# A change to a kernel

A Trainium2 kernel in raw Bass. Each change is traced through the code before it is run; then its result is given, and at the end why.

## The inputs

From the reference program:

~~~python
D_MODEL = 1024
BATCH = 1
SEQ = 256
DEPTH = 2
CHUNK = 64
N_MIXERS = 2
N_ATTN_LAYERS = (DEPTH + 1) // 2
N_REC_LAYERS = DEPTH // 2
N_HEADS = 16
HEAD_DIM = D_MODEL // N_HEADS
LEFT_CHUNKS = 8
BAND_CHUNKS = LEFT_CHUNKS + 1
BAND = BAND_CHUNKS * CHUNK
MAX_REL_DIST = 128
N_REL = 2 * MAX_REL_DIST + 1
NEG_INF = -1e30
D_RNN = D_MODEL
N_RG_BLOCKS = 8
RG_BLOCK = D_RNN // N_RG_BLOCKS
CONV_WIDTH = 4
RG_C = 8.0
D_FF = 4 * D_MODEL
RMS_EPS = 1e-6
N_A = DEPTH // 2
N_B = DEPTH - N_A
PLE_DIM = 256
RWKV_HEAD = 64
RWKV_HEADS = D_MODEL // RWKV_HEAD
DECAY_LORA = 64
ICLR_LORA = 64
GN_EPS = 64e-5
DIFF_HEAD = 64
DIFF_HEADS = D_MODEL // (2 * DIFF_HEAD)
ROPE_DIMS = DIFF_HEAD // 4
ROPE_THETA = 500000.0
Q_BLOCK = 128
NORM_EPS = 1e-6
SUBLN_EPS = 1e-5
_drawn_inputs = setup_inputs
def setup_inputs(seed=0):
    out = dict(first_inputs(seed))
    for name, value in second_inputs(seed + 1).items():
        if name != "x":
            out[name + "_2"] = value
    return out
def setup_inputs(seed=0):
    import zlib
    import numpy as np
    out = dict(_drawn_inputs(seed))
    spreads = {}
    factors = {'rec_b_ga': 8.0,
     'rec_b_gx': 8.0,
     'norm_post_2': 3.445,
     'a_lnx_g_2': 4.387,
     'a_lnx_b_2': 3.594,
     'kv_norm_2': 4.99,
     'b_subln_2': 6.981,
     'ple_norm_2': 3.707}
    for name, (base, spread) in spreads.items():
        noise = np.random.default_rng([zlib.crc32(name.encode()), seed]).standard_normal(out[name].shape)
        drawn = base * np.exp(spread * noise) if base else spread * noise
        out[name] = jnp.asarray(drawn.astype(out[name].dtype))
    for name, factor in factors.items():
        out[name] = (out[name] * factor).astype(out[name].dtype)
    return out
~~~

## The kernel

This version passes the check below. Parts that the changes do not touch are left out, as marked.

~~~python
from contextlib import ExitStack
import numpy as np
import concourse.bass as bass
from concourse import mybir
ALU = mybir.AluOpType
ACT = mybir.ActivationFunctionType
F32 = mybir.dt.float32
F32R = mybir.dt.float32r
AX = mybir.AxisListType
P = 128
SEQ, D = 256, 1024
NT, KT = SEQ // P, D // P
HALF = 512
HEADS, HD = 16, 64
EPS = 1e-6
PIECE = 1024
RING = 8
W_QKV, W_O, W_MLP0, W_REC, W_RO, W_MLP1 = 0, 6, 8, 24, 29, 31
W_RKVG, W_OUT_A, W_PLE0, W_KVQG, W_OUT_B, W_PLE1, W_TILES = 47, 55, 57, 60, 68, 70, 73
REC = ["x0", "x1", "x2", "x3", "x4", "x5", "g0", "x6", "x7", "g1", "y0", "y1", "g2", "g3", "y2", "y3", "y4", "y5", "y6", "y7"]
# ... lines 21 to 26 stand in the diff
    SPLITS.append(SPLITS[-1] + (_m not in PLAIN_PIECES))
COLS = ["norm_mix0", "norm_mix1", "norm_mlp0", "norm_mlp1", "b_in_x", "b_in_y", "conv_w0", "conv_w1", "conv_w2",
        "conv_w3", "conv_b", "b_ga", "b_gx", "a_param", "norm_pre0", "norm_pre1", "kv_norm",
        "mu0", "mu1", "mu2", "mu3", "mu4", "mu5"]
ROWS = ["b_o", "norm_final", "w0", "a0", "k_k", "k_a", "r_k", "lnx_g", "lnx_b", "norm_post0", "ple_norm0",
# ... lines 32 to 65 left out
def build(nc, x, w, cols, rows, consts, relt, lora1, lora2, pT, lam, out):
    with ExitStack() as ctx:
        def sb(name, shape):
            return ctx.enter_context(nc.sbuf_tensor(name, shape, F32))
        def sem(name):
            return ctx.enter_context(nc.semaphore(name))
        ring = sb("ring", [P, RING, PIECE])
# ... lines 73 to 82 left out
        psum = ctx.enter_context(nc.psum_tensor("psum", [P, 8, HALF], F32))
# ... lines 84 to 86 left out
        ident = C("ident")
        def c8(name):
            return col[:, COLS.index(name), :]
# ... lines 90 to 95 left out
        def view(off, *dims):
            n = int(np.prod(dims))
            assert off + n <= ARENA, (off, dims)
            return shaped(arena[:, off:off + n], dims)
# ... lines 100 to 104 left out
        def high(m, *dims):
            return shaped(high_r[:, PIECE * (m % RING):PIECE * (m % RING + 1)], dims)
        def read(v):
            return v.bitcast(F32)
        def low(m, *dims):
            return shaped(ring_r[:, m % RING, :], dims)
# ... lines 111 to 115 left out
        S = 2048
        high_r = place_r("high_r", 12 * S, RING * PIECE)
        piece_landed = [sem(f"piece_landed{i}") for i in range(RING)]
        high_made, low_made, piece_used = sem("high_made"), sem("low_made"), sem("piece_used")
# ... lines 120 to 123 left out
        stat_sum, stat_var, stat_root, rstd_ready = sem("stat_sum"), sem("stat_var"), sem("stat_root"), sem("rstd_ready")
        h_ready = sem("h_ready")
        tp_filled = sem("tp_filled")
        tp_act, tp_dve = sem("tp_act"), sem("tp_dve")
        out_stored = sem("out_stored")
        N_STATS = 12
        ss, var, root, rstd = little(2 * N_STATS), little(2 * N_STATS), little(2 * N_STATS), little(2 * N_STATS)
# ... lines 131 to 133 left out
        BANK_OF, ACT_BANKS, DVE_BANKS, PREVIOUS, _last = [], [0], [0], [], {}
# ... lines 135 to 142 left out
        def bank_out(eng, g):
            if ACT_BANKS[g + 1]:
                eng.wait_ge(tp_act, ACT_BANKS[g + 1])
            if DVE_BANKS[g + 1]:
                eng.wait_ge(tp_dve, DVE_BANKS[g + 1])
        def pe_transposes(pe, inst, src, ready=None):
            for b in range(4):
                if ready is not None:
                    ready(b)
                g = 4 * inst + b
                if PREVIOUS[g] is not None:
                    bank_out(pe, PREVIOUS[g])
                for j in range(2):
                    for t in range(NT):
                        ins = nc.tensor.transpose(psum[:, BANK_OF[g], (2 * j + t) * P:(2 * j + t + 1) * P],
                                                  src[:, t, (2 * b + j) * P:(2 * b + j + 1) * P], ident)
                ins.then_inc(tp_filled, 1)
# ... lines 160 to 178 left out
        def evacuate(eng, inst, b, dst, gain=None):
# ... lines 180 to 193 left out
            ins.then_inc(tp_act if on_act else tp_dve, 1)
        def evacuate_high(act, inst, *pairs, between=None):
            for b in range(4):
                g = 4 * inst + b
                act.wait_ge(tp_filled, g + 1)
                for dst, gain in pairs:
                    if gain is None:
                        ins = nc.scalar.copy(dst[:, 2 * b:2 * b + 2, :], filling(g))
                    else:
                        for j in range(2):
                            k = 2 * b + j
                            ins = nc.scalar.activation(dst[:, k, :], filling(g)[:, j, :], ACT.Copy, scale=gain[:, k:k + 1])
                ins.then_inc(tp_act, 1)
                if between is not None:
                    between(b)
        def evacuate_low(dve, inst, *triples):
            for b in range(4):
                g = 4 * inst + b
                dve.wait_ge(tp_act, ACT_BANKS[g + 1])
                for hi, dst, gain in triples:
                    if gain is None:
                        u = slice(2 * b, 2 * b + 2)
                        ins = nc.vector.tensor_tensor(dst[:, u, :], filling(g), read(hi[:, u, :]), ALU.subtract)
                    else:
                        for j in range(2):
                            k = 2 * b + j
                            ins = nc.vector.scalar_tensor_tensor(out=dst[:, k, :], in0=filling(g)[:, j, :],
                                                                 scalar=gain[:, k:k + 1], in1=read(hi[:, k, :]),
                                                                 op0=ALU.mult, op1=ALU.subtract)
                ins.then_inc(tp_dve, 1)
# ... lines 224 to 230 stand in the diff
            sem(n) for n in ("sc_done", "sc_read", "mx_ready", "exp_done", "pt_filled", "pt_copied", "pv_done", "o_ready"))
        bias_ready = [sem(f"bias_ready{i}") for i in range(2)]
        z_relu, zz_ready, z_high, z_low = sem("z_relu"), sem("zz_ready"), sem("z_high"), sem("z_low")
        mask_set = sem("mask_set")
        x_read, y_read, xc_ready, gates_read, og_high, og_low = (
            sem(n) for n in ("x_read", "y_read", "xc_ready", "gates_read", "og_high", "og_low"))
        scan_done, cb_ready = sem("scan_done"), sem("cb_ready")
        xn_ready, pad_zero, decay_ready, decay_part, m2_ready, m_ready, g_ready = (
            sem(n) for n in ("xn_ready", "pad_zero", "decay_ready", "decay_part", "m2_ready", "m_ready", "g_ready"))
        lor_landed, lam_landed = sem("lor_landed"), sem("lam_landed")
        mix_ready, lora_filled, lora_out, lora2_filled, lora2_read, sig_ready, cum_filled, cum_prev, decays, last_filled, last_read = (
            sem(n) for n in ("mix_ready", "lora_filled", "lora_out", "lora2_filled", "lora2_read", "sig_ready",
                             "cum_filled", "cum_prev", "decays", "last_filled", "last_read"))
        proj_act, proj_dve, kk_raw, kk_sq, kk_var, kk_root, kk_unit, k_ready, beta_kap, khat, bonus = (
            sem(n) for n in ("proj_act", "proj_dve", "kk_raw", "kk_sq", "kk_var", "kk_root", "kk_unit", "k_ready",
                             "beta_kap", "khat", "bonus"))
        hg_ready, h_tile0 = sem("hg_ready"), sem("h_tile0")
        part_sq, part_gain, h_half, gate_gain = sem("part_sq"), sem("part_gain"), sem("h_half"), sem("gate_gain")
        core_filled, core_dve, core_act, core_pool = ([sem(f"{n}{b}") for b in range(2)] for n in
                                                      ("core_filled", "core_dve", "core_act", "core_pool"))
        state_filled, state_ready, ys_filled, y_sq, y_var, y_root, y_ready, bv_ready, y_cent = (
            sem(n) for n in ("state_filled", "state_ready", "ys_filled", "y_sq", "y_var", "y_root", "y_ready",
# ... lines 253 to 262 stand in the diff
        on = view(5 * S, NT, D)
        bias = view(6 * S, HEADS, 384)
        sbuf_s = view(9 * S, 3, 384)
        sbuf_pt = view(9 * S + 1152, 2, 384)
        XT = 30720
        XH, XL, XBH, XBL = (shaped(place_r(name, at * S, S), (KT, SEQ)) for name, at in
                            (("x_high", 10), ("x_low", 11), ("xb_high", 6), ("xb_low", 7)))
        xT2, xTb2 = (XH, XL), (XBH, XBL)
# ... lines 271 to 275 left out
        QKV = [(qn, 0), (kn, 0), (vn, 0), (qn, 1), (kn, 1), (vn, 1)]
        QKV_BANK = [0, 2, 0, 2, 0, 0]
        O_BANK = [2, 3, 0, 1]
# ... lines 279 to 284 left out
        def used_piece(eng, m):
            eng.wait_ge(piece_used, m + 1)
        def used(eng, n):
            used_piece(eng, 4 * n + 3)
        def piece_ready(pe, m):
            if m in PLAIN_PIECES:
                pe.wait_ge(piece_landed[m % RING], 16 * (m // RING + 1))
            else:
                pe.wait_ge(low_made, SPLITS[m] + 1)
        def parts(lhs, rhs):
            return ((lhs[0], rhs[0]), (lhs[0], rhs[1]), (lhs[1], rhs[0]))
        def transposed(pe, inst):
            return lambda i: bank_out(pe, 4 * inst + i)
        def pe_piece(pe, n, i, bank, lhs):
            m = 4 * n + i
            for t in range(NT):
                tt = slice(t * P, (t + 1) * P)
                for j in range(2):
                    k = 2 * i + j
                    if n in PLAIN:
                        pairs = ((lhs[:, k, tt], raw(m, 2, HALF)[:, j, :]),)
                    else:
                        pairs = parts([x_[:, k, tt] for x_ in lhs], (high(m, 2, HALF)[:, j, :], low(m, 2, HALF)[:, j, :]))
                    for q, (a, b) in enumerate(pairs):
# ... lines 309 to 314 stand in the diff
                if ready is not None:
                    ready(i)
                if i == 0 and banks_free is not None:
                    banks_free(pe, c)
                pe_piece(pe, n, i, 2 * (c % 2), lhs)
        def pe_linear(pe, first, chunks, lhs, banks_free=None, ready=None):
            for c in range(chunks):
                pe_chunk(pe, first + c, c, lhs, banks_free, ready if c == 0 else None)
        def pe_feature_tile(pe, m, out, ready=None):
# ... lines 324 to 329 left out
            ins.then_inc(piece_used, 1)
# ... lines 331 to 354 left out
        U = [view(WORK + 4096 * b, GR, 5, HD) for b in range(2)]
        OFF = [view(WORK + 4096 * b + 2560, 2, GR, HD) for b in range(2)]
        WU = [view(WORK + 4096 * b + 2560, GR, P) for b in range(2)]
        XX = [view(WORK + 4096 * b + 3584, GR, HD) for b in range(2)]
        HF = KT // 2
        Sg = [[None] + [view(at + 256 * g, HF, 64) for g in range(3)] for at in (WORK + 8192, WORK)]
        stmp = [view(at + 768, HF, 64) for at in (WORK + 8192, WORK)]
        STATE_BANK, YS_BANKS = [3, 4], [(3, 7), (5, 6)]
        xg = view(9 * S, KT, SEQ)
        bonus_v = row[:, 0:2, :]
        bon = little(32).rearrange("p (t h) -> p t h", t=NT)
# ... lines 366 to 374 stand in the diff
        mixture = {"k": xm[0], "w": view(4 * S, KT, SEQ), "a": view(5 * S, KT, SEQ), "v": xm[0], "r": xm[1], "g": xg}
        hg = view(2 * S, NT, D)
        DVE_AT = {s_: i for i, s_ in enumerate(["x0", "x1", 1, 2, 3, 4, 5, 6, 7, 8, 9, 10, 11])}
        ACT_AT = {s_: i for i, s_ in enumerate([2, 3, 4, 6, 8, 10, 11])}
        PE_AT = {s_: i for i, s_ in enumerate(["x0", "x1"] + list(range(1, 12)))}
# ... lines 380 to 392 left out
        KVQG = [(kD, 0), (qD, 0), (vD, 0), (kD, 1), (qD, 1), (vD, 1), (gD, 0), (gD, 1)]
        KVQG_BANK = [0, 2, 0, 2, 0, 0, 0, 0]
# ... lines 395 to 412 left out
        def project_act(act, c):
            dst, half = QKV[c]
            used(act, W_QKV + c)
            nc.scalar.activation(dst[:, 0, half * HALF:(half + 1) * HALF], psum[:, QKV_BANK[c], :], ACT.Copy,
                                 scale=rstd[:, 0:1]).then_inc(qkv_act, 1)
        def project_dve(dve, c):
            dst, half = QKV[c]
# ... lines 420 to 457 left out
        def head_outputs(dve, settle, g):
# ... lines 459 to 461 left out
            dst = on[:, :, 4 * g * HD:(4 * g + 4) * HD].rearrange("p t (h d) -> p h t d", d=HD)
            src = psum[:, O_BANK[g], :].rearrange("p (h t d) -> p h t d", t=NT, d=HD)
            nc.vector.tensor_tensor(dst, src, rsum[:, 4 * g:4 * g + 4, :].unsqueeze(3).broadcast_to([P, 4, NT, HD]),
                                    ALU.mult).then_inc(o_ready, 1)
        def mlp_dve(dve, settle, m, i):
# ... lines 467 to 480 left out
            for t in range(NT):
# ... lines 482 to 490 left out
                ins.then_inc(h_tile0 if t == 0 else h_ready, 1)
        def mlp_pe(pe, m, inst):
            for kind, c in mlp_order():
                for f in range(4):
# ... lines 495 to 499 left out
                    else:
# ... lines 501 to 512 left out
                        ins.then_inc(piece_used, 1)
# ... lines 514 to 523 left out
        def _(sp):
            sp.dma_start(h[:, :, :], x.rearrange("(t p) d -> p t d", p=P)).then_inc(x_landed, 16)
            sp.dma_start(ident, consts[:, 0:P]).then_inc(par_landed, 16)
            sp.dma_start(col[:, :, :], cols).then_inc(par_landed, 16)
            for m in range(4 * W_TILES):
                if m in (8, 12):
                    half = slice(8 * (m == 12), 8 * (m == 12) + 8)
# ... lines 531 to 543 stand in the diff
            def low_until(until):
                for m in range(made[0], until):
                    if m not in PLAIN_PIECES:
                        pool.wait_ge(high_made, SPLITS[m] + 1)
# ... lines 548 to 553 left out
            def load_row(r):
                pool.dma_start(row[:, r % 5, :], bass.AP(rows.tensor, r * D, [[0, P], [1, D]])).then_inc(row_landed[r % 5], 16)
# ... lines 556 to 567 left out
            pool.wait_ge(h_ready, 3)
# ... lines 569 to 649 left out
            pool.dma_start(pT_sb, pT[:, 1]).then_inc(lor_landed, 16)
            low_until(4 * W_TILES)
        @block.scalar
        def _(act):
            engines["act"] = act
            steps = [0]
            def settle(ins):
                steps[0] += 1
                ins.then_inc(act_step, 1)
                act.wait_ge(act_step, steps[0])
            def moments(i, src=h, tiles_ready=None):
                for t in range(NT):
                    if tiles_ready is not None:
# ... lines 663 to 669 stand in the diff
            def split_until(until):
                for m in range(made[0], min(until, LAST)):
                    if m not in PLAIN_PIECES:
                        act.wait_ge(piece_landed[m % RING], 16 * (m // RING + 1))
                        if m >= RING:
                            used_piece(act, m - RING)
                        nc.scalar.copy(high(m), raw(m)).then_inc(high_made, 1)
                made[0] = max(made[0], until)
            def split_for(n):
                split_until(4 * n + 4 + AHEAD)
# ... lines 680 to 684 left out
            act.wait_ge(rstd_ready, 1)
# ... lines 686 to 695 left out
            act.wait_ge(h_ready, 1)
# ... lines 697 to 699 left out
            nc.scalar.activation(spt[1], spt[0], ACT.Exp, scale=-1.0).then_inc(decay_part, 1)
# ... lines 701 to 707 left out
            def conv_start(i):
                used_piece(act, REC_AT[f"x{2 * i + 1}"])
                for j in range(2):
                    f = 2 * i + j
                    nc.scalar.activation(xb[:, f, 3:], psum[:, i, j * SEQ:(j + 1) * SEQ], ACT.Identity, bias=c8("b_in_x")[:, f:f + 1])
                    ins = nc.scalar.activation(xc[:, f, :], psum[:, i, j * SEQ:(j + 1) * SEQ], ACT.Identity, bias=cb[:, f:f + 1],
                                               scale=c8("conv_w3")[:, f:f + 1])
# ... lines 715 to 747 left out
            for q in range(2):
                act.wait_ge(m2_ready, q + 1)
                nc.scalar.activation(th[:, 4 * q:4 * q + 4, :], th[:, 4 * q:4 * q + 4, :], ACT.Sqrt,
                                     scale=0.25).then_inc(m_ready, 1)
# ... lines 752 to 784 left out
            def pair_out(c):
                return psum[:, 2 * (c % 2):2 * (c % 2) + 2, :]
# ... lines 787 to 829 left out
            def y_deviation(half):
                act.wait_ge(y_var, half + 1)
                u = slice(8 * half, 8 * half + 8)
                nc.scalar.activation(rt_y[:, :, u], vr_y[:, :, u], ACT.Sqrt).then_inc(y_root, 1)
# ... lines 834 to 864 left out
            y_square(1)
            y_deviation(1)
            for j in range(2):
# ... lines 868 to 912 stand in the diff
                hl, bank = slice(j * HALF, (j + 1) * HALF), KVQG_BANK[c]
                if c < 6:
                    ins = nc.scalar.activation(dst[:, 0, hl], psum[:, bank, :], ACT.Copy, scale=rstd[:, 16:17])
# ... lines 916 to 925 left out
            def heads_square(g):
                act.wait_ge(pv_done, HEADS + 4 * g + 4)
                dst = oD2[:, :, g * HALF:(g + 1) * HALF].rearrange("p t (h d) -> p h t d", d=P)
                src = psum[:, 2:4, :].rearrange("p b (h t d) -> p (b h) t d", h=2, t=NT)
                nc.scalar.activation(dst, src, ACT.Square).then_inc(o_sq, 1)
            def heads_root(g):
                act.wait_ge(o_var, g + 1)
                u = slice(4 * g, 4 * g + 4)
                nc.scalar.activation(rt_y[:, :, u], vr_y[:, :, u], ACT.Sqrt).then_inc(o_root, 1)
            for hh in range(HEADS + 2):
# ... lines 936 to 964 left out
                if hh >= 3 and hh % 2 == 1:
                    g = (hh - 3) // 2
                    act.wait_ge(pt_filled, HEADS + g + 1)
                    if g >= 2:
                        act.wait_ge(pv_done, HEADS + g - 1)
                    nc.scalar.copy(pt2[:, g % 2, :], psum[:, 6 + g % 2, 0:384]).then_inc(pt_copied, 1)
# ... lines 971 to 978 stand in the diff
            steps = [0]
            def settle(ins):
                steps[0] += 1
# ... lines 982 to 993 stand in the diff
                    for t in range(NT):
                        part = h[:, t, c * HALF:(c + 1) * HALF]
                        ins = nc.vector.tensor_tensor(part, psum[:, 2 * (c % 2) + t, :], part, ALU.add)
                    ins.then_inc(h_half if c == 0 else h_ready, 1)
# ... lines 998 to 1055 left out
            def row_of(name):
                r = ROWS.index(name)
                dve.wait_ge(row_landed[r % 5], 16 * (r // 5 + 1))
                return row[:, r % 5, :]
# ... lines 1060 to 1216 left out
            def next_state(half, g):
                dve.wait_ge(state_filled, 2 * half + g)
                src = psum[:, STATE_BANK[half], 256 * (g - 1):256 * g].rearrange("p (f n) -> p f n", f=HF)
                settle(nc.vector.tensor_tensor(stmp[half], src, MN[:, half * HF:(half + 1) * HF, N_OF[g], :], ALU.add))
                nc.vector.tensor_tensor(Sg[half][g + 1], stmp[half], pcg(half, g), ALU.mult).then_inc(state_ready, 1)
            def take_outputs(half, par):
                dve.wait_ge(ys_filled, half + 1)
                for t, r_ in ((0, slice(64, P)), (1, slice(0, P))):
                    part = yN[r_, t, half * HALF:(half + 1) * HALF].rearrange("p (f c d) -> p f c d", c=2, d=HD)[:, :, par]
                    src = psum[r_, YS_BANKS[half][par], 256 * t:256 * t + 256].rearrange("p (f d) -> p f d", f=HF)
# ... lines 1227 to 1250 left out
            for pp in range(GROUPS):
                for s_ in ("x0", "x1", 1, 2, 3, 4, 5, 6, 7, 8, 9, 10, 11):
                    for b in range(2):
# ... lines 1254 to 1275 left out
                        elif s_ == 1:
                            src = psum[:, B:B + 4:2, 0:256].rearrange("p h (q n) -> p h q n", q=4)
# ... lines 1278 to 1314 left out
            rescale(1)
            weight_bias(1)
            for j in range(2):
# ... lines 1318 to 1367 stand in the diff
            nc.vector.tensor_reduce(lams, lamp, AX.X, ALU.add).then_inc(lam_sum, 1)
            rms(8)
            dve.wait_ge(lam_exp, 1)
            settle(nc.vector.tensor_tensor(nlam, lame[:, 1:2], lame[:, 0:1], ALU.subtract))
            nc.vector.tensor_scalar(nlam, nlam, -LAM0, None, ALU.add).then_inc(lam_done, 1)
            def kvqg_dve(c):
                dst, j = KVQG[c]
# ... lines 1375 to 1387 left out
            def heads_norm(g):
# ... lines 1389 to 1391 left out
                dst = oD[:, :, hl].rearrange("p t (h d) -> p h t d", d=P)
                src = psum[:, 2:4, :].rearrange("p b (h t d) -> p (b h) t d", h=2, t=NT)
                per_head = rs_y[:, :, u].rearrange("p t h -> p h t").unsqueeze(3).broadcast_to([P, 4, NT, P])
                nc.vector.tensor_tensor(dst, src, per_head, ALU.mult).then_inc(o_taken, 1)
                dve.wait_ge(o_taken, g + 1)
# ... lines 1397 to 1401 left out
            for hh in range(HEADS + 1):
# ... lines 1403 to 1412 left out
                if hh >= 2 and hh % 2 == 0:
# ... lines 1414 to 1417 left out
                    nc.vector.reciprocal(rd[g % 2], sums[:, 2 * g:2 * g + 2, :]).then_inc(rd_ready, 1)
# ... lines 1419 to 1426 left out
                    heads_norm(0)
            heads_gate(0)
            heads_var(1)
# ... lines 1430 to 1438 stand in the diff
            pe.wait_ge(x_landed, 16)
            pe_transposes(pe, T_H0, h)
            def qkv_out(n):
# ... lines 1442 to 1595 left out
                    ins = nc.tensor.matmul(psum[:, 4, 4 * f + 2 * t:4 * f + 2 * t + 2], Pd[:, t, f * P:(f + 1) * P], C("last"),
                                           start=True, stop=True)
# ... lines 1598 to 1765 left out
            gate_piece(0, 0)
            state_step(1, 2)
            gate_piece(0, 1)
# ... lines 1769 to 1804 stand in the diff
                if i == 1:
                    pe.wait_ge(roped, 1)
                    for b in range(2):
# ... lines 1808 to 1812 left out
            for hh in range(HEADS + 5):
# ... lines 1814 to 1833 left out
                if hh == 14:
                    kvqg_out(6)
                    pe.wait_ge(o_taken, 1)
# ... lines 1837 to 1845 left out
                if 3 <= hh < HEADS + 3 and hh % 2 == 1:
# ... lines 1847 to 1849 left out
                        pe.wait_ge(pt_copied, HEADS + g - 1)
                    for j in range(3):
                        ins = nc.tensor.transpose(psum[:, 6 + g % 2, j * P:(j + 1) * P], sd[:, (2 * g) % 4, j * P:(j + 1) * P], ident)
# ... lines 1853 to 1859 stand in the diff
    tiles = []
    def cols_tile(wm, c):
        tiles.append(wm[:, c * HALF:(c + 1) * HALF].reshape(KT, P, HALF).transpose(1, 0, 2).reshape(P, 4096))
# ... lines 1863 to 1890 left out
    gates = np.stack([f(n)[0].reshape(4, 2, P, P) for n in ("rec_w_ga", "rec_w_gx")], 1)
    both = np.stack([gates, gates], 1).transpose(4, 0, 1, 2, 3, 5).reshape(P, 4096)
# ... lines 1893 to 1947 left out
~~~

## The check

Each version is built for the chip and then run in the instruction-level simulator with its race detector on. The run must end, and the outputs must be finite and agree with the reference within bounds. A version can fail by a data race, a semaphore race, a deadlock, NaN or inf, wrong values, a read of memory that it has not written, or a refusal by the build. The simulator fills memory that was never written with NaN and refuses most reads of bytes that still belong to an earlier tile.

## Change 1, to the kernel above

~~~diff
--- before.py
+++ after.py
@@ -21,6 +21,7 @@
 REC_AT = {name: 4 * W_REC + i for i, name in enumerate(REC)}
 PLAIN = {W_PLE0, W_PLE1} | set(range(W_RKVG, W_RKVG + 8))
 PLAIN_PIECES = {REC_AT[f"g{i}"] for i in range(4)} | {4 * n + i for n in PLAIN for i in range(4)}
+UNUSED_PIECES = {4 * n + i for n in (W_PLE0, W_PLE1) for i in (2, 3)}
 MLP_TILES = set(range(W_MLP0, W_MLP0 + 16)) | set(range(W_MLP1, W_MLP1 + 16))
 SPLITS = [0]
 for _m in range(4 * W_TILES):
@@ -224,7 +225,34 @@
         def evacuated(eng, inst):
             bank_out(eng, 4 * inst + 3)
         def h_halves(pe, n):
-            return lambda b: pe.wait_ge(h_half, {1: 1, 3: 2, 6: 3, 7: 4, 8: 5}[n]) if b < 2 else pe.wait_ge(h_ready, n)
+            return lambda b: pe.wait_ge(h_half, {1: 1, 3: 2}[n]) if b < 2 else pe.wait_ge(h_ready, n)
+        def token_cols(t):
+            return slice(t * P, (t + 1) * P)
+        def filled_slot(g):
+            return psum[:, BANK_OF[g], :].rearrange("p (j n) -> p j n", j=4)
+        def pe_transpose_slots(pe, inst, src, t):
+            for q in range(2):
+                g = 4 * inst + 2 * t + q
+                if PREVIOUS[g] is not None:
+                    bank_out(pe, PREVIOUS[g])
+                for j in range(4):
+                    ins = nc.tensor.transpose(filled_slot(g)[:, j, :], src[:, t, (4 * q + j) * P:(4 * q + j + 1) * P], ident)
+                ins.then_inc(tp_filled, 1)
+        def evacuate_slot_high(act, inst, i, dst):
+            g, t, q = 4 * inst + i, i // 2, i % 2
+            act.wait_ge(tp_filled, g + 1)
+            nc.scalar.copy(dst[:, 4 * q:4 * q + 4, token_cols(t)], filled_slot(g)).then_inc(tp_act, 1)
+        def evacuate_slot_low(dve, inst, i, hi, lo):
+            g, t, q = 4 * inst + i, i // 2, i % 2
+            dve.wait_ge(tp_act, ACT_BANKS[g + 1])
+            u = slice(4 * q, 4 * q + 4)
+            nc.vector.tensor_tensor(lo[:, u, token_cols(t)], filled_slot(g), read(hi[:, u, token_cols(t)]),
+                                    ALU.subtract).then_inc(tp_dve, 1)
+        def STAT(i):
+            return i + 1 if i < 6 else 7
+        def norm_cols(e, t):
+            i = (6, 7, 9, 10)[e]
+            return slice(2 * i + t, 2 * i + t + 1)
         engines = {}
         qkv_act, qkv_dve = sem("qkv_act"), sem("qkv_dve")
         sc_done, sc_read, mx_ready, exp_done, pt_filled, pt_copied, pv_done, o_ready = (
@@ -253,10 +281,12 @@
                              "bv_ready", "y_cent"))
         r_ready = sem("r_ready")
         ys_taken = sem("ys_taken")
-        e_act, gate_act, ge_ready = sem("e_act"), sem("gate_act"), sem("ge_ready")
+        gate_act, ge_ready = sem("gate_act"), sem("ge_ready")
         kv_act, kv_dve, roped, lam_sum, lam_exp, comb_ready, o_act, o_sq, o_var, o_root, od_ready, o_taken, rd_ready, b_scaled = (
             sem(n) for n in ("kv_act", "kv_dve", "roped", "lam_sum", "lam_exp", "comb_ready", "o_act", "o_sq", "o_var",
                              "o_root", "od_ready", "o_taken", "rd_ready", "b_scaled"))
+        n_var, n_root, h_token, out_pass, gate_pass, e_done, xb_high, xb_low = (
+            sem(n) for n in ("n_var", "n_root", "h_token", "out_pass", "gate_pass", "e_done", "xb_high", "xb_low"))
         lam_done, w2_tile0 = sem("lam_done"), sem("w2_tile0")
         qn, kn, vn = (view(i * S, NT, D) for i in (0, 1, 2))
         qT, kT = view(3 * S, KT, SEQ), view(4 * S, KT, SEQ)
@@ -309,6 +339,21 @@
                         ins = nc.tensor.matmul(psum[:, bank + t, :], a, b, start=(k == 0 and q == 0),
                                                stop=(k == KT - 1 and q == len(pairs) - 1))
             ins.then_inc(piece_used, 1)
+        def pe_pass(pe, n, t, bank, lhs, first=False, last=False, ready=None):
+            for i in range(4):
+                m = 4 * n + i
+                if first:
+                    piece_ready(pe, m)
+                if ready is not None:
+                    ready(i)
+                for j in range(2):
+                    k = 2 * i + j
+                    for q, (a, b) in enumerate(parts([x_[:, k, token_cols(t)] for x_ in lhs],
+                                                     (high(m, 2, HALF)[:, j, :], low(m, 2, HALF)[:, j, :]))):
+                        ins = nc.tensor.matmul(psum[:, bank, :], a, b, start=(k == 0 and q == 0), stop=(k == KT - 1 and q == 2))
+                if last:
+                    ins.then_inc(piece_used, 1)
+            return ins
         def pe_chunk(pe, n, c, lhs, banks_free, ready=None):
             for i in range(4):
                 piece_ready(pe, 4 * n + i)
@@ -366,9 +411,9 @@
         pc = little(32).rearrange("p (f g) -> p f g", f=KT)
         nrm = [[little(16).rearrange("p (t h) -> p t h", t=NT) for _ in range(2)] for _ in range(2)]
         mu_y, vr_y, rt_y, rs_y = (little(32).rearrange("p (t h) -> p t h", t=NT) for _ in range(4))
-        eN, ge = view(4 * S, NT, D), view(5 * S, NT, D)
+        ge = view(5 * S, NT, D)
         pss = [little(4).rearrange("p (c t) -> p c t", c=2) for _ in range(4)]
-        posted = view(6 * S, NT, D)
+        posted = view(4 * S, NT, D)
         pT_sb = view(7 * S, 2, SEQ)
         MIXES = ["k", "w", "a", "r", "g", "v"]
         MU = {"r": 0, "k": 1, "v": 2, "g": 3, "w": 4, "a": 5}
@@ -531,13 +576,15 @@
                     sp.dma_start(bias[:, half, :], relt[:, half, :]).then_inc(bias_ready[m == 12], 16)
                 if m >= RING:
                     used_piece(sp, m - RING)
-                sp.dma_start(ring[:, m % RING, :], w[m]).then_inc(piece_landed[m % RING], 16)
+                cols_ = slice(0, 8) if m in UNUSED_PIECES else slice(0, PIECE)
+                sp.dma_start(ring[:, m % RING, cols_], w[m][:, cols_]).then_inc(piece_landed[m % RING], 16)
                 if m == 14:
                     sp.dma_start(con[:, P:], consts[:, P:]).then_inc(con_landed, 16)
             else:
-                sp.wait_ge(h_ready, 9)
-                sp.dma_start(out.rearrange("(t p) d -> p t d", p=P), h[:, :, :]).then_inc(out_stored, 16)
-                sp.wait_ge(out_stored, 16)
+                for t in range(NT):
+                    sp.wait_ge(h_token, 7 + t)
+                    sp.dma_start(out.rearrange("(t p) d -> p t d", p=P)[:, t, :], h[:, t, :]).then_inc(out_stored, 16)
+                sp.wait_ge(out_stored, 32)
         @block.gpsimd
         def _(pool):
             made = [0]
@@ -663,7 +710,7 @@
                         act.wait_ge(*tiles_ready[t])
                     ins = nc.scalar.activation(junk_at(i)[:, t, :], src[:, t, :], ACT.Square, accum_out=ss[:, 2 * i + t:2 * i + t + 1])
                 ins.then_inc(stat_sum, 1)
-                act.wait_ge(stat_var, i + 1)
+                act.wait_ge(stat_var, STAT(i))
                 nc.scalar.activation(root[:, 2 * i:2 * i + 2], var[:, 2 * i:2 * i + 2], ACT.Sqrt).then_inc(stat_root, 1)
             made = [0]
             LAST = 4 * W_TILES
@@ -868,45 +915,80 @@
                 used(act, W_RKVG + 6 + j)
                 nc.scalar.activation(gN[:, :, j * HALF:(j + 1) * HALF], pair_out(j), ACT.Silu).then_inc(proj_act, 1)
                 split_until(4 * W_OUT_A + 4 * j + 4)
-            def post_root(i):
-                act.wait_ge(stat_var, i + 1)
-                nc.scalar.activation(root[:, 2 * i:2 * i + 2], var[:, 2 * i:2 * i + 2], ACT.Sqrt).then_inc(stat_root, 1)
+            def token_root(e, t):
+                act.wait_ge(n_var, 2 * e + t + 1)
+                nc.scalar.activation(root[:, norm_cols(e, t)], var[:, norm_cols(e, t)], ACT.Sqrt).then_inc(n_root, 1)
             def square_half(src, c, t, e):
                 nc.scalar.activation(view(8 * S, NT, D)[:, t, c * HALF:(c + 1) * HALF], src, ACT.Square,
                                      accum_out=pss[e][:, c, t:t + 1]).then_inc(part_sq, 1)
-            def out_norm(i, first, e_n):
-                for c in range(2):
-                    split_for(first + c)
-                    used(act, first + c)
-                    square_half(pair_out(c)[:, 0], c, 0, 2 * e_n)
-                    act.wait_ge(part_gain, 4 * e_n + 2 * c + 1)
-                    square_half(pair_out(c)[:, 1], c, 1, 2 * e_n)
-                post_root(i)
-            def embed(i, tile, e_n, T):
-                split_for(tile)
-                used(act, tile)
-                for c in range(2):
-                    ins = nc.scalar.copy(eN[:, :, c * HALF:(c + 1) * HALF], pair_out(c))
-                ins.then_inc(e_act, 1)
-                evacuate_high(act, T, (XH, None))
-                for c in range(2):
-                    split_for(tile + 1 + c)
-                    used(act, tile + 1 + c)
+            def out_norm(first, e_n, gates):
+                e = 2 * e_n
+                split_for(first)
+                used(act, first)
+                square_half(pair_out(0)[:, 0], 0, 0, e)
+                act.wait_ge(part_gain, 4 * e_n + 1)
+                square_half(pair_out(0)[:, 1], 0, 1, e)
+                split_until(4 * first + 8)
+                act.wait_ge(out_pass, e_n + 1)
+                square_half(pair_out(1)[:, 0], 1, 0, e)
+                token_root(e, 0)
+                split_until(4 * gates + 2)
+                used(act, first + 1)
+                square_half(pair_out(1)[:, 1], 1, 1, e)
+            def embed(tile, e_n, T, ahead):
+                e, gates = 2 * e_n + 1, tile + 1
+                evacuate_slot_high(act, T, 0, XH)
+                token_root(2 * e_n, 1)
+                evacuate_slot_high(act, T, 1, XH)
+                split_until(4 * gates + 4)
+                def gate_out(c, t):
                     hl = slice(c * HALF, (c + 1) * HALF)
-                    nc.scalar.activation(ge[:, :, hl], pair_out(c), ACT.Sigmoid).then_inc(gate_act, 1)
-                    act.wait_ge(ge_ready, 2 * e_n + c + 1)
-                    for t in range(NT):
-                        square_half(ge[:, t, hl], c, t, 2 * e_n + 1)
-                post_root(i)
+                    nc.scalar.activation(ge[:, t, hl], psum[:, 4 + c + 2 * t, :], ACT.Sigmoid).then_inc(gate_act, 1)
+                def gate_square(c, t):
+                    act.wait_ge(ge_ready, 4 * e_n + 2 * c + t + 1)
+                    square_half(ge[:, t, c * HALF:(c + 1) * HALF], c, t, e)
+                act.wait_ge(gate_pass, 2 * e_n + 1)
+                gate_out(0, 0)
+                evacuate_slot_high(act, T, 2, XH)
+                evacuate_slot_high(act, T, 3, XH)
+                split_until(4 * gates + 8)
+                gate_square(0, 0)
+                used(act, gates)
+                gate_out(0, 1)
+                gate_square(0, 1)
+                split_until(ahead - 1)
+                act.wait_ge(gate_pass, 2 * e_n + 2)
+                gate_out(1, 0)
+                gate_square(1, 0)
+                token_root(e, 0)
+                split_until(ahead)
+                used(act, gates + 1)
+                gate_out(1, 1)
+                gate_square(1, 1)
+                token_root(e, 1)
             evacuate_high(act, T_YA, (XH, None))
-            out_norm(6, W_OUT_A, 0)
-            embed(7, W_PLE0, 0, T_H6)
-            act.wait_ge(h_ready, 7)
-            evacuate_high(act, T_H7, (XBH, c8("kv_norm")), (XH, c8("norm_pre1")))
-            moments(8)
+            out_norm(W_OUT_A, 0, W_PLE0 + 1)
+            embed(W_PLE0, 0, T_H6, 4 * W_KVQG + 5)
+            def two_inputs(t):
+                for dst, gain, done in ((XBH, c8("kv_norm"), xb_high), (XH, c8("norm_pre1"), tp_act)):
+                    for q in range(2):
+                        g = 4 * T_H7 + 2 * t + q
+                        act.wait_ge(tp_filled, g + 1)
+                        if dst is XH:
+                            act.wait_ge(xb_low, 2 * t + q + 1)
+                        for j in range(4):
+                            k = 4 * q + j
+                            ins = nc.scalar.activation(dst[:, k, token_cols(t)], filled_slot(g)[:, j, :], ACT.Copy,
+                                                       scale=gain[:, k:k + 1])
+                        ins.then_inc(done, 1)
+                    if t == 0 and dst is XBH:
+                        split_until(4 * W_KVQG + 8)
+            two_inputs(0)
+            two_inputs(1)
+            moments(8, tiles_ready=((h_token, 3), (h_token, 4)))
             act.wait_ge(lam_sum, 1)
             nc.scalar.activation(lame, lams, ACT.Exp).then_inc(lam_exp, 1)
-            act.wait_ge(rstd_ready, 9)
+            act.wait_ge(rstd_ready, 7)
             def kvqg_act(c):
                 dst, j = KVQG[c]
                 used(act, W_KVQG + c)
@@ -971,8 +1053,8 @@
             heads_square(1)
             heads_root(1)
             evacuate_high(act, T_OB, (XH, None))
-            out_norm(9, W_OUT_B, 1)
-            embed(10, W_PLE1, 1, T_H8)
+            out_norm(W_OUT_B, 1, W_PLE1 + 1)
+            embed(W_PLE1, 1, T_H8, LAST)
         @block.vector
         def _(dve):
             engines["dve"] = dve
@@ -982,12 +1064,12 @@
                 ins.then_inc(dve_step, 1)
                 dve.wait_ge(dve_step, steps[0])
             def rms(i, n=D, eps=EPS):
-                dve.wait_ge(stat_sum, i + 1 if i < 6 else i - 1)
+                dve.wait_ge(stat_sum, STAT(i))
                 nc.vector.tensor_scalar(var[:, 2 * i:2 * i + 2], ss[:, 2 * i:2 * i + 2], 1.0 / n, eps, ALU.mult,
                                         ALU.add).then_inc(stat_var, 1)
-                dve.wait_ge(stat_root, i + 1)
+                dve.wait_ge(stat_root, STAT(i))
                 nc.vector.reciprocal(rstd[:, 2 * i:2 * i + 2], root[:, 2 * i:2 * i + 2]).then_inc(rstd_ready, 1)
-                dve.wait_ge(rstd_ready, i + 1)
+                dve.wait_ge(rstd_ready, STAT(i))
             def residual(first, chunks=2):
                 for c in range(chunks):
                     used(dve, first + c)
@@ -1318,50 +1400,87 @@
                 hl = slice(j * HALF, (j + 1) * HALF)
                 dve.wait_ge(proj_act, 7 + j)
                 nc.vector.tensor_tensor(yN[:, :, hl], yN[:, :, hl], gN[:, :, hl], ALU.mult).then_inc(y_ready, 1)
-            def add_normed(i, e):
-                dve.wait_ge(part_sq, 4 * e + 4)
-                rows2 = slice(2 * i, 2 * i + 2)
-                settle(nc.vector.tensor_tensor(ss[:, rows2], pss[e][:, 0, :], pss[e][:, 1, :], ALU.add))
-                nc.vector.tensor_scalar(var[:, rows2], ss[:, rows2], 1.0 / D, EPS, ALU.mult, ALU.add).then_inc(stat_var, 1)
-                dve.wait_ge(stat_root, i + 1)
-                nc.vector.reciprocal(rstd[:, rows2], root[:, rows2]).then_inc(rstd_ready, 1)
-                dve.wait_ge(rstd_ready, i + 1)
+            def token_variance(e, t):
+                dve.wait_ge(part_sq, 4 * e + 3 + t)
+                cs = norm_cols(e, t)
+                settle(nc.vector.tensor_tensor(ss[:, cs], pss[e][:, 0, t:t + 1], pss[e][:, 1, t:t + 1], ALU.add))
+                nc.vector.tensor_scalar(var[:, cs], ss[:, cs], 1.0 / D, EPS, ALU.mult, ALU.add).then_inc(n_var, 1)
+            def token_add(e, t):
+                dve.wait_ge(n_root, 2 * e + t + 1)
+                if e > 0:
+                    dve.wait_ge(h_token, 2 * e + t - 1)
+                cs = norm_cols(e, t)
+                settle(nc.vector.reciprocal(rstd[:, cs], root[:, cs]))
                 for c in range(2):
                     hl = slice(c * HALF, (c + 1) * HALF)
-                    for t in range(NT):
-                        ins = nc.vector.scalar_tensor_tensor(out=h[:, t, hl], in0=posted[:, t, hl],
-                                                             scalar=rstd[:, 2 * i + t:2 * i + t + 1], in1=h[:, t, hl],
-                                                             op0=ALU.mult, op1=ALU.add)
-                    ins.then_inc(h_half if c == 0 else h_ready, 1)
-            def out_gain(i, first, e_n, name):
-                g_ = row_of(name)
-                for c in range(2):
+                    ins = nc.vector.scalar_tensor_tensor(out=h[:, t, hl], in0=posted[:, t, hl], scalar=rstd[:, cs], in1=h[:, t, hl],
+                                                         op0=ALU.mult, op1=ALU.add)
+                ins.then_inc(h_token, 1)
+            def out_gain(first, e_n, name, T):
+                g_, e = row_of(name), 2 * e_n
+                def gain_of(c, t):
                     hl = slice(c * HALF, (c + 1) * HALF)
-                    used(dve, first + c)
-                    for t in (1, 0):
-                        if t == 0:
-                            dve.wait_ge(part_sq, 8 * e_n + 2 * c + 1)
-                        nc.vector.tensor_tensor(posted[:, t, hl], psum[:, 2 * c + t, :], g_[:, hl], ALU.mult).then_inc(part_gain, 1)
+                    nc.vector.tensor_tensor(posted[:, t, hl], psum[:, 2 * c + t, :], g_[:, hl], ALU.mult).then_inc(part_gain, 1)
+                used(dve, first)
+                gain_of(0, 1)
+                dve.wait_ge(part_sq, 8 * e_n + 1)
+                gain_of(0, 0)
+                dve.wait_ge(out_pass, e_n + 1)
+                dve.wait_ge(part_sq, 8 * e_n + 3)
+                gain_of(1, 0)
+                token_variance(e, 0)
+                dve.wait_ge(part_gain, 4 * e_n + 3)
+                token_add(e, 0)
+                used(dve, first + 1)
+                dve.wait_ge(part_sq, 8 * e_n + 4)
+                gain_of(1, 1)
+                token_variance(e, 1)
+                evacuate_slot_low(dve, T, 0, XH, XL)
+                evacuate_slot_low(dve, T, 1, XH, XL)
                 dve.wait_ge(part_gain, 4 * e_n + 4)
-                add_normed(i, 2 * e_n)
-            def embed_dve(i, e_n, T, name):
-                evacuate_low(dve, T, (XH, XL, None))
-                dve.wait_ge(e_act, e_n + 1)
-                g_ = row_of(name)
-                for c in range(2):
-                    dve.wait_ge(gate_act, 2 * e_n + c + 1)
-                    hl = slice(c * HALF, (c + 1) * HALF)
-                    nc.vector.tensor_tensor(ge[:, :, hl], ge[:, :, hl], eN[:, :, hl], ALU.mult).then_inc(ge_ready, 1)
-                    dve.wait_ge(ge_ready, 2 * e_n + c + 1)
-                    settle(nc.vector.tensor_tensor(posted[:, :, hl], ge[:, :, hl],
-                                                   g_[:, hl].unsqueeze(1).broadcast_to([P, NT, HALF]), ALU.mult))
-                add_normed(i, 2 * e_n + 1)
+                token_add(e, 1)
+            def embed_dve(tile, e_n, T, name):
+                g_, e = row_of(name), 2 * e_n + 1
+                def gated(c, t):
+                    n, hl = 4 * e_n + 2 * c + t + 1, slice(c * HALF, (c + 1) * HALF)
+                    dve.wait_ge(gate_act, n)
+                    if t == 0:
+                        dve.wait_ge(e_done, e_n + 1)
+                    else:
+                        used(dve, tile)
+                    nc.vector.tensor_tensor(ge[:, t, hl], ge[:, t, hl], psum[:, 2 * c + t, :], ALU.mult).then_inc(ge_ready, 1)
+                    if c == 0 and t == 0:
+                        evacuate_slot_low(dve, T, 2, XH, XL)
+                        evacuate_slot_low(dve, T, 3, XH, XL)
+                    dve.wait_ge(ge_ready, n)
+                    settle(nc.vector.tensor_tensor(posted[:, t, hl], ge[:, t, hl], g_[:, hl], ALU.mult))
+                gated(0, 0)
+                gated(0, 1)
+                for t in range(NT):
+                    gated(1, t)
+                    token_variance(e, t)
+                    token_add(e, t)
             evacuate_low(dve, T_YA, (XH, XL, None))
-            out_gain(6, W_OUT_A, 0, "norm_post0")
-            dve.wait_ge(h_ready, 6)
-            embed_dve(7, 0, T_H6, "ple_norm0")
-            dve.wait_ge(h_ready, 7)
-            evacuate_low(dve, T_H7, (XBH, XBL, c8("kv_norm")), (XH, XL, c8("norm_pre1")))
+            out_gain(W_OUT_A, 0, "norm_post0", T_H6)
+            embed_dve(W_PLE0, 0, T_H6, "ple_norm0")
+            for t in range(NT):
+                for q in range(2):
+                    dve.wait_ge(xb_high, 2 * t + q + 1)
+                    for j in range(4):
+                        k = 4 * q + j
+                        ins = nc.vector.scalar_tensor_tensor(out=XBL[:, k, token_cols(t)], in0=filled_slot(4 * T_H7 + 2 * t + q)[:, j, :],
+                                                             scalar=c8("kv_norm")[:, k:k + 1], in1=read(XBH[:, k, token_cols(t)]),
+                                                             op0=ALU.mult, op1=ALU.subtract)
+                    ins.then_inc(xb_low, 1)
+                for q in range(2):
+                    g = 4 * T_H7 + 2 * t + q
+                    dve.wait_ge(tp_act, ACT_BANKS[g + 1])
+                    for j in range(4):
+                        k = 4 * q + j
+                        ins = nc.vector.scalar_tensor_tensor(out=XL[:, k, token_cols(t)], in0=filled_slot(g)[:, j, :],
+                                                             scalar=c8("norm_pre1")[:, k:k + 1], in1=read(XH[:, k, token_cols(t)]),
+                                                             op0=ALU.mult, op1=ALU.subtract)
+                    ins.then_inc(tp_dve, 1)
             dve.wait_ge(lam_landed, 16)
             lv = lamb.rearrange("p (a b) d -> p a b d", b=2)
             settle(nc.vector.tensor_tensor(lamp, lv[:, :, 0, :], lv[:, :, 1, :], ALU.mult))
@@ -1430,9 +1549,8 @@
             heads_norm(1)
             heads_gate(1)
             evacuate_low(dve, T_OB, (XH, XL, None))
-            out_gain(9, W_OUT_B, 1, "norm_post1")
-            dve.wait_ge(h_ready, 8)
-            embed_dve(10, 1, T_H8, "ple_norm1")
+            out_gain(W_OUT_B, 1, "norm_post1", T_H8)
+            embed_dve(W_PLE1, 1, T_H8, "ple_norm1")
         @block.tensor
         def _(pe):
             pe.wait_ge(par_landed, 32)
@@ -1769,36 +1887,55 @@
             state_outputs(1)
             for n in range(2, 8):
                 gate_piece(n // 4, n % 4)
+            def out_product(first, e_n, ready, free=None):
+                pe_chunk(pe, first, 0, xT2, None, ready)
+                if free is not None:
+                    free()
+                pe_pass(pe, first + 1, 0, 2, xT2, first=True).then_inc(out_pass, 1)
+                pe_pass(pe, first + 1, 1, 3, xT2, last=True)
             def embed_pe(tile, e_n, T):
                 pe.wait_ge(lor_landed, 48 + 16 * e_n)
-                pe.wait_ge(part_sq, 8 * e_n + 4)
-                pe.wait_ge(part_gain, 4 * e_n + 4)
-                for c in range(2):
+                for t in range(NT):
+                    pe.wait_ge(h_token, 4 * e_n + t + 1)
+                    pe_transpose_slots(pe, T, h, t)
                     for k in range(2):
-                        m = 4 * tile + 2 * c + k
-                        piece_ready(pe, m)
-                        for t in range(NT):
-                            ins = nc.tensor.matmul(psum[:, 2 * c + t, :], pT_sb[:, k, t * P:(t + 1) * P],
+                        m = 4 * tile + k
+                        if t == 0:
+                            piece_ready(pe, m)
+                        for c in range(2):
+                            ins = nc.tensor.matmul(psum[:, 2 * c + t, :], pT_sb[:, k, token_cols(t)],
                                                    raw(m)[:, c * HALF:(c + 1) * HALF], start=(k == 0), stop=(k == 1))
-                        ins.then_inc(piece_used, 1)
-                pe_transposes(pe, T, h, h_halves(pe, 6 + 2 * e_n))
-                pe.wait_ge(e_act, e_n + 1)
-                pe_linear(pe, tile + 1, 2, xT2, None, transposed(pe, T))
+                        if t == 1:
+                            ins.then_inc(piece_used, 1 if k == 0 else 3)
+                    if t == 0:
+                        ins.then_inc(e_done, 1)
+                    gate = pe_pass(pe, tile + 1, t, 4 + 2 * t, xT2, first=t == 0, last=t == 1,
+                                   ready=lambda i: bank_out(pe, 4 * T + 2 * t + i // 2))
+                    if t == 0:
+                        gate.then_inc(gate_pass, 1)
+                pe_pass(pe, tile + 2, 0, 5, xT2, first=True).then_inc(gate_pass, 1)
+                pe_pass(pe, tile + 2, 1, 7, xT2, last=True)
             pe_transposes(pe, T_YA, yN, lambda b: pe.wait_ge(y_ready, b // 2 + 1))
-            pe_linear(pe, W_OUT_A, 2, xT2, None, transposed(pe, T_YA))
+            out_product(W_OUT_A, 0, transposed(pe, T_YA))
             embed_pe(W_PLE0, 0, T_H6)
-            pe_transposes(pe, T_H7, h, h_halves(pe, 7))
+            def xb_slot(t):
+                return lambda i: pe.wait_ge(xb_low, 2 * t + i // 2 + 1)
+            def x_slot(t):
+                return lambda i: bank_out(pe, 4 * T_H7 + 2 * t + i // 2)
+            pe.wait_ge(h_token, 3)
+            pe_transpose_slots(pe, T_H7, h, 0)
+            pe_pass(pe, W_KVQG, 0, KVQG_BANK[0], xTb2, first=True, ready=xb_slot(0))
+            pe.wait_ge(h_token, 4)
+            pe_transpose_slots(pe, T_H7, h, 1)
+            pe_pass(pe, W_KVQG + 1, 0, KVQG_BANK[1], xT2, first=True, ready=x_slot(0))
+            pe_pass(pe, W_KVQG, 1, KVQG_BANK[0] + 1, xTb2, last=True, ready=xb_slot(1))
+            pe_pass(pe, W_KVQG + 1, 1, KVQG_BANK[1] + 1, xT2, last=True, ready=x_slot(1))
             def kvqg_out(n):
                 pe.wait_ge(kv_act, n)
                 pe.wait_ge(kv_dve, min(n, 6))
             def kvqg_piece(c, i):
                 piece_ready(pe, 4 * (W_KVQG + c) + i)
                 pe_piece(pe, W_KVQG + c, i, KVQG_BANK[c], KVQG_X[c])
-            for c in range(2):
-                for i in range(4):
-                    if c == 0:
-                        transposed(pe, T_H7)(i)
-                    kvqg_piece(c, i)
             kvqg_out(1)
             for i in range(4):
                 kvqg_piece(2, i)
@@ -1853,7 +1990,7 @@
                     ins.then_inc(pt_filled, 1)
             pe_transposes(pe, T_OB, oD, lambda b: pe.wait_ge(od_ready, b // 2 + 1))
             kvqg_out(8)
-            pe_linear(pe, W_OUT_B, 2, xT2, lambda pe, c: pe.wait_ge(o_taken, 2) if c == 1 else None, transposed(pe, T_OB))
+            out_product(W_OUT_B, 1, transposed(pe, T_OB), lambda: pe.wait_ge(o_taken, 2))
             embed_pe(W_PLE1, 1, T_H8)
 def layout(inp):
     f = lambda n: np.ascontiguousarray(np.asarray(inp[n]))
~~~

### Trace

1. Hunks in order.
- `UNUSED_PIECES` names pieces 2 and 3 of both PLE tiles.
- Slot helpers, `STAT` and `norm_cols` are added, and `h_halves` shrinks.
- `e_act` goes; `n_var`, `n_root`, `h_token`, `out_pass`, `gate_pass`, `e_done`, `xb_high` and `xb_low` come.
- `pe_pass` accumulates one token tile in one bank.
- `eN` goes and `posted` moves from 6S to 4S.
- SP loads 8 columns of unused pieces and stores `out` per token tile.
- ACT, DVE and PE get new output, embedding and KVQG sequences.

2. Statistics counts. `stat_var` and `stat_root` are used for 0 to 5 and for 8, since 6, 7, 9 and 10 now use `n_var`/`n_root`. `STAT(8)` is 7, and `act.wait_ge(rstd_ready, 7)` agrees. `token_variance(e, t)` waits for `part_sq >= 4e+3+t`. ACT squares in the order (c0,t0), (c0,t1), (c1,t0), (c1,t1), so the third increment covers token 0 and the fourth token 1. `n_root` rises in the same e, t order. Counts agree.

3. Can `h` be updated too early? `token_add(1,0)` waits for `h_token >= 1`, `(1,1)` for 2, `(3,1)` for 6; the final stores wait for 7 and 8. T_H6 transposes of `h[:,0]` precede slots 0 and 1, which DVE evacuates before it reaches `token_add(1,0)`. Slots 2 and 3 are evacuated inside `gated(0,0)`, before `token_add(1,1)`. The WAR hazard closes.

4. PSUM in the output product. Chunk 0 fills banks 0 and 1, the passes banks 2 and 3. ACT squares bank 0 while DVE multiplies bank 1; `part_gain` then `part_sq` exchange them. For bank 2 both wait for `out_pass`, and DVE also for `part_sq >= 8e_n+3`. For bank 3 DVE waits for `part_sq >= 8e_n+4`. For the second layer `free()` waits for `o_taken >= 2` before bank 2. No two engines share a bank there.

5. PSUM in the embedding. E for token 0 goes to banks 0 and 2 after `h_token >= 1`; DVE had read both, and ACT's squares were awaited. Token 1 uses banks 1 and 3 after `h_token >= 2`. Gate products use 4 and 5 for token 0, 6 and 7 for token 1. The `BANK_OF` table is left out; if T_H6 occupies 4 to 7 in order, `bank_out(4*T+2*t+i//2)` frees each bank before its gate pass. `gate_pass`, `used(act, gates)` and `used(act, gates+1)` cover ACT's reads. The printed waits support this arrangement.

6. Can PE, ACT, DVE and the ring wait in a circle? W_PLE0 = 57 gives pieces 228 to 231, the gates 232 to 239. ACT's split to 236 needs uses of 224 to 227, released by `out_product`. Its split to 240 needs 228 to 231, released at token 1; that needs `h_token` 2, which needs `n_root` 2, and ACT has already issued that root. Splitting 240 to 243 needs 232 to 235, released by gate 0 token 1, whose slots 2 and 3 both engines have evacuated by then. Piece 244 needs 236, released by the last gate pass. W_KVQG and W_KVQG+1 hold pieces 240 to 247, exactly RING = 8. No cycle appears. Pool's waits there are left out.

7. T_H7. `xb_high` then `xb_low` then XH then XL alternates the readers of each slot: ACT's XH pass on q waits for `xb_low >= 2t+q+1`. PE waits for `xb_low` for XB and `bank_out` for X. Bank 0 is written after `h_token >= 3`, banks 2, 1 and 3 after 4, when the E values have been read. XH is overwritten only after PE's in-order transposes following its gate matmuls. XBH at 6S no longer overlaps `posted`. This closes.

8. Does E keep its values? The old code read `raw(4*tile+2*c+k)[:, c*HALF:(c+1)*HALF]`; the new one reads piece k for both c. The same column offset applied to piece 2+k suggests that pieces 2 and 3 duplicate 0 and 1, as a 256 by 1024 weight fills just two. The layout lines are left out, so this is likely rather than shown. DVE's PSUM input is a single one, multiplied by SBUF `ge`, which is legal.

9. Who orders the reuse of the unused pieces' ring slots? SP issues piece 230 with `ring[:, m % RING, cols_]`, slot 6, columns 0:8. Later it issues 238, also slot 6, columns 0:1024, after `used_piece(sp, 230)`, that is `piece_used >= 231`. The old PE called `piece_ready(pe, m)` for all four pieces before releasing them. The new PE calls it only for 228 and 229, then does `ins.then_inc(piece_used, 1 if k == 0 else 3)`, taking the count from 229 to 232. So the release of 230 and 231 carries no knowledge of their landing.

10. Can another wait supply that edge? ACT and Pool skip pieces in `PLAIN_PIECES`. PE waits on `low_made` for 232 to 235, which stem from slots 0 to 3; the waits for 228 and 229 are on slots 4 and 5. SP's waits for 232 to 237 are on `piece_used` 225 to 230. No printed line waits for `piece_landed[6] >= 16*29` before 238 is issued. The Trainium skill's DMA page says that two DMAs, even through one engine and queue, are not ordered in their writes, and only the full completion count gives the order. The two DMAs both write slot 6, columns 0:8. Piece 239 against 231 repeats this in slot 7, and 290/291 against 282/283 in slots 2 and 3.

11. Is the later consumer at least protected? ACT waits for `piece_landed[6] >= 16*(238//8+1)` = 480, which needs both transfers in full. So it cannot start early, and this count is not a semaphore race. The order of the two writes stays open: a late piece 230 could leave its eight columns over gate weights.

12. Weighing. Counts, banks and ring progress close. The fault left is an unordered DMA write pair on ring slots 6 and 7, then 2 and 3, present on every schedule as a missing edge although the time gap is long. A detector that treats one queue as ordered would let it through. The forecast is a data race, with moderate confidence.

Verdict before the run: it fails with a data race (chance of passing: 44 in 100).

### Result

The version passed the check. It also gave the right result on a Trainium2 chip.

## Why change 1 passed

A near version failed with a data race:

~~~text
PsumBankConflict: PSUM bank conflict (core 0): DVE READ(psum) and the earlier Activation READ(psum) both use PSUM bank 4, partitions 0-31, and nothing orders them: the earlier instruction is Activation instruction #562 and engine DVE is only synchronized with Activation instructions through #551.
Prior Instruction I-2696 : ACT Activation out=[dt.float32r@x_high_51_set+768:[[2048, 128], [1, 128]]] in=[dt.float32@psum_set+2432:[[4096, 128], [1, 128]], 0, dt.float32@col_set+123:[[184, 128], [1, 1]], 0] func=ActivationFunctionType.Copy  update:S[tp_act]++1
[cut]
~~~

From that version to this one:

~~~diff
--- before.py
+++ after.py
@@ -975,4 +975,6 @@
                         g = 4 * T_H7 + 2 * t + q
                         act.wait_ge(tp_filled, g + 1)
+                        if dst is XH:
+                            act.wait_ge(xb_low, 2 * t + q + 1)
                         for j in range(4):
                             k = 4 * q + j
~~~

The tightest place is T_H7. Each PSUM slot is read four times: ACT writes XBH, DVE writes XBL, ACT writes XH, DVE writes XL. The order in this version is `xb_high`, then `act.wait_ge(xb_low, 2 * t + q + 1)`, then `tp_act` before DVE's XL read.

The near version lacked only the middle wait. Its message shows what follows. ACT's input offset 2432 is 4*512 + 384, so bank 4, j=3. Its output offset 768 is k=3 of token 0, and it increments `tp_act`. This is the last XH activation of slot 0. DVE was synchronized only through #551. Counting back from #562: four XH activations, three split copies and four XBH activations for q=1 leave #551 as the last XBH activation of q=0. The DVE read is therefore likely the XBL one, released by `xb_high` alone.

The rule is in the message and in the Trainium skill's PSUM page: two engines may not use one bank and quadrant unordered, even when both only read.

The ring's unused pieces are closed too. PE releases 230 and 231 only at `t == 1`, after gate pass 0 has waited for pieces 232 to 235. By the skill's DMA page, piece 232's full count implies that each engine's earlier writes landed.

The trace in hindsight. Steps 9 and 10 went wrong. Step 9 said that the release of 230 and 231 "carries no knowledge of their landing", and step 10 dismissed the waits for 232 to 235 because they "stem from slots 0 to 3". A wait on another slot was assumed to say nothing about these.

The printed order shows otherwise. At `t == 0` PE runs `pe_pass(pe, tile + 1, ..., first=t == 0, ...)`, whose `piece_ready` reaches ACT's `piece_landed` wait for 232 through `low_made` and `high_made`. Only later does `ins.then_inc(piece_used, 1 if k == 0 else 3)` run. SP issued 230 and 231 before 232, and all span 128 partitions, so 16 engines.

The DMA page calls the increment a strongly ordered write that lands after every earlier write from that engine. Step 10 used the page's no-order warning without this part. The same chain, through 284, covers 282 and 283. Step 11 is wrong where it says that the order of the two writes stays open: piece 230 has landed before PE releases it, and SP issues 238 only after that release, so it cannot leave its columns over the gate weights. Step 12's missing edge "on every schedule" falls with it. Step 7 did find the wait that mattered at T_H7.

To carry over. When a change drops landing waits for DMAs whose slots are reused, check whether the release follows the full completion of a later DMA of the same queue on the same 16 engines. When two engines alternate reads of one PSUM bank, check a wait at every hand-over.
